# Hybrid layer: attention, LRU and convolution mixing, then routed experts

A Trainium2 kernel in raw Bass, and a series of changes to it. Each change is traced through the code, then its result is given.

The kernel normalises 256 tokens, projects them, mixes them through attention, LRU and convolution branches, adds the residual, and then applies experts chosen by a router. SP streams weights by DMA into eight `ring` places, each with its own `piece_in` semaphore; four places serve the mixing projections and all eight serve the experts. Experts run in quads of four items, each item being gate, up and down matrices in six halves, and `piece_used` tells SP when PE has finished with a place. PE multiplies into PSUM banks, ScalarE and VectorE evacuate them, and VectorE adds the combined outputs to `x_acc`. Explicit semaphores order all engines, and further quads run only when the router's table lists extra items.

## The inputs

The reference program's inputs, by name, type and shape:

~~~text
x: float32 [1, 256, 2048]
norm_mix: float32 [1, 2048]
w_in: float32 [1, 2048, 5376]
conv_a_w: float32 [1, 4, 768]
conv_a_b: float32 [1, 768]
lru_wa: float32 [1, 6, 128, 128]
lru_ba: float32 [1, 768]
lru_wx: float32 [1, 6, 128, 128]
lru_bx: float32 [1, 768]
lru_lam: float32 [1, 768]
conv_b_w: float32 [1, 3, 512]
q_norm: float32 [1, 128]
k_norm: float32 [1, 128]
mix_norm: float32 [1, 2048]
w_out: float32 [1, 2048, 2048]
norm_ffn: float32 [1, 2048]
w_router_group: float32 [1, 2048, 4]
b_router_group: float32 [1, 4]
w_router_expert: float32 [1, 2048, 32]
b_router_expert: float32 [1, 32]
w_gate: float32 [1, 32, 2048, 512]
w_up: float32 [1, 32, 2048, 512]
w_down: float32 [1, 32, 512, 2048]
~~~

## The kernel

This version passes the check below. Parts that the changes do not touch are left out, as marked.

~~~python
from contextlib import ExitStack
import numpy as np
import concourse.bass as bass
from concourse import mybir
F32 = mybir.dt.float32
F32R = mybir.dt.float32r
BF16 = mybir.dt.bfloat16
I32 = mybir.dt.int32
ALU = mybir.AluOpType
ACT = mybir.ActivationFunctionType
AX = mybir.AxisListType.X
P = 128
EPS = 1e-6
MASKED = -1e30
LRU_C = 8.0
def hymba_layer(nc, x, norm_mix, w_in, conv_a_w, conv_a_b, lru_wa, lru_ba, lru_wx, lru_bx, lru_lam,
                conv_b_w, q_norm, k_norm, mix_norm, w_out, norm_ffn, w_router_group, b_router_group,
                w_router_expert, b_router_expert, w_gate, w_up, w_down, out):
    _, SEQ, D = x.shape
    TILES = SEQ // P
    KC = D // P
    CONV_A, D_LRU = conv_a_w.shape[1:]
    CONV_B, D_CONV = conv_b_w.shape[1:]
    HA, HB = D_LRU // P, D_CONV // P
    HC = (w_in.shape[2] - 2 * D_LRU - 3 * D_CONV) // 3 // P
    NG = w_router_group.shape[2]
    NE = w_router_expert.shape[2]
    EG = NE // NG
    F = w_gate.shape[3]
    FC = F // P
    assert (TILES, KC, FC, HA, HB, HC) == (2, 16, 4, 6, 4, 6)
    PW = 256
    PIECE = KC * PW * 4
    MIX_RING, MOE_RING = 4, 8
    BLK_XA, BLK_GA, BLK_BG = 0, HA, 2 * HA
    BLK_CG, BLK_XB = BLK_BG + HB, BLK_BG + 2 * HB
    BLK_Q = BLK_BG + 3 * HB
    BLK_K, BLK_V = BLK_Q + HC, BLK_Q + 2 * HC
# ... lines 39 to 42 left out
    N_IN = len(order)
    N_OUT = D // PW
    N_MIX = N_IN + N_OUT
    S_XA, S_V, S_GA, S_XB, S_CG, S_BG = 6, 9, 12, 15, 17, 19
    Y_ORDER = (3, 0, 1, 2)
    PARTS = 6
    SLOTS = 32
    QI = 4
    QUADS = NE // QI
    XQ = 4
    NX = XQ * QI
    NI = NE + NX + QI
    H = KC // 2
    DB = D // 4
    x_t = x[0].rearrange("(t p) d -> t p d", p=P)
    out_t = out[0].rearrange("(t p) d -> t p d", p=P)
    w_in_p = w_in[0].rearrange("(c p) n -> p c n", p=P)
    w_out_p = w_out[0].rearrange("(c p) n -> p c n", p=P)
    w_gate_p = w_gate[0].rearrange("e (p c) f -> e p c f", c=KC)
    w_up_p = w_up[0].rearrange("e (p c) f -> e p c f", c=KC)
    w_down_p = w_down[0].rearrange("e (p c) n -> e p c n", c=FC)
    with ExitStack() as ctx:
        def sem(name):
            return ctx.enter_context(nc.semaphore(name))
        base = 16512
        def at(name, shape, dt, offset):
            return nc.alloc_sbuf_tensor_at(name, [P] + shape, dt, offset=base + offset)
        o_proj = 6 * PIECE + TILES * D * 4 + 2 * KC * SEQ * 4
        w_split = at("w_split", [4, 4, 2, PW], F32R, 4 * PIECE)
        w_hi, w_lo = w_split[:, :, :, 0, :], w_split[:, :, :, 1, :]
        ring_at = [i * PIECE for i in range(6)] + [o_proj + 16 * SEQ * 4 + i * PIECE for i in range(2)]
        ring = [at(f"ring{i}", [KC * PW], F32, ring_at[i]) for i in range(MOE_RING)]
        o = 6 * PIECE
        x_acc = at("x_acc", [TILES, D], F32, o)
        conv_a = at("conv_a", [HA, SEQ], F32, o)
        lru_u = at("lru_u", [HA, SEQ], F32, o + HA * SEQ * 4)
        o += TILES * D * 4
        hT = at("hT", [KC, 2, SEQ], F32R, o)
        hT_hi, hT_lo = hT[:, :, 0, :], hT[:, :, 1, :]
        y_parts = at("y_parts", [KC, 2, SEQ], F32R, o)
        y_hi, y_lo = y_parts[:, :, 0, :], y_parts[:, :, 1, :]
        x_exp = at("x_exp", [KC, QI * SLOTS], F32, o)
        y_item = at("y_item", [2, DB], F32, o + 8192)
        give = at("give", [2, TILES, P], F32, o + 12288)
        o += KC * SEQ * 4
        gate_sb = at("gate_sb", [F], F32, o)
        up_sb = at("up_sb", [F], F32, o + 2048)
        silu_sb = at("silu_sb", [FC, SLOTS], F32, o + 4096)
        hidT = at("hidT", [FC, SLOTS], F32, o + 4608)
        pick = at("pick", [TILES, QI, SLOTS], F32, o + 5120)
        pick_gate = at("pick_gate", [TILES, QI, SLOTS], F32, o + 6144)
        rank_item = at("rank_item", [TILES, NI], F32, o + 8192)
        gate_item = at("gate_item", [TILES, NI], F32, o + 8704)
        small = at("small", [640], F32, o + 9216)
        logitsT = at("logitsT", [SEQ], F32, o + 12288)
        chosen = at("chosen", [TILES, QI, SLOTS], F32, o + 13312)
        o += KC * SEQ * 4
        h_tok = at("h_tok", [TILES, D], F32, o)
        squares_x = at("squares_x", [TILES, D], F32, o + TILES * D * 4)
        proj = at("proj", [BLK_V, SEQ], F32, o)
        x2_perm = at("x2_perm", [TILES, KC, P], F32, o)
        lru_w = at("lru_w", [2, HA, P], F32, o + BLK_BG * SEQ * 4)
        lru_a = at("lru_a", [HA, SEQ], F32, o + BLK_BG * SEQ * 4)
# ... lines 106 to 118 left out
        ones = at("ones", [P], F32, o + 512)
        w_rt = at("w_rt", [KC, NG + NE], F32, o + 1024)
        o += 1024 + KC * (NG + NE) * 4
        before = at("before", [P], BF16, o)
        ones_b = at("ones_b", [P], BF16, o + 256)
# ... lines 124 to 126 left out
        prm = at("prm", [96], F32, o + 1280)
        gain_ffn = at("gain_ffn", [KC], F32, o + 1664)
        b_rt = at("b_rt", [NG + NE], F32, o + 1728)
        desc = at("desc", [12], F32, o + 1888)
        iota_e = at("iota_e", [NX + QI + NE], F32, o + 1952)
        tab = at("tab", [2 + NX], I32, o + 2176)
        c_eps = at("c_eps", [1], F32, o + 2272)
        lru_c = at("lru_c", [HA], F32, o + 2304)
        lru_t = at("lru_t", [3, HA], F32, o + 2336)
        ssq = at("ssq", [TILES, 12], F32, o + 2432)
        sel_b = at("sel_b", [TILES, NE], BF16, o + 2528)
        squares = at("squares", [TILES, PW], F32, o + 2688)
        gain_mix = at("gain_mix", [KC], F32, o + 2688 + 2048)
        table_scratch = at("table_scratch", [8], F32, o + 2688 + 2112)
        assert base + o + 2688 + 2144 <= 229344
        scores = [scores0, scores1, scores2]
        R_CA, R_CAB = 0, CONV_A * HA
        R_BA, R_BX, R_LAM = R_CAB + HA, R_CAB + 2 * HA, R_CAB + 3 * HA
        R_CB = R_LAM + HA
        R_MIX = R_CB + CONV_B * HB
        R_Q, R_K = R_MIX + KC, R_MIX + KC + 1
        R_FFN = R_K + 1
        R_ALL = R_FFN + KC
# ... lines 150 to 157 left out
        PARS = 16 * len(prm_sources)
        ROUTER_PARS = 16 * 5
        banks = ctx.enter_context(nc.psum_tensor("banks", [P, 8, 512], F32))
        bank = [banks[:, i, :] for i in range(8)]
        AUX = 4
        HEAD_ACT = (D // 2, D // 2 + D // 8)
# ... lines 164 to 167 left out
        lru_in, x_again, out_done = sem("lru_in"), sem("x_again"), sem("out_done")
        piece_in = [sem(f"piece_in{i}") for i in range(MOE_RING)]
        consts_ready = sem("consts_ready")
        hi_ready, lo_ready = sem("hi_ready"), sem("lo_ready")
# ... lines 172 to 197 left out
        x2_perm_ready = sem("x2_perm_ready")
        x2T_full, x2T_ready, x2T_used = sem("x2T_full"), sem("x2T_ready"), sem("x2T_used")
        logitsT_full, logitsT_ready = sem("logitsT_full"), sem("logitsT_ready")
        logits_full, e_ready, sub_ready = sem("logits_full"), sem("e_ready"), sem("sub_ready")
        sel_ready, rank_full = sem("sel_ready"), sem("rank_full")
        table_ready = sem("table_ready")
        piece_used = sem("piece_used")
        gate_folded, fold_full, further_done = sem("gate_folded"), sem("fold_full"), sem("further_done")
        gate_out, up_out = sem("gate_out"), sem("up_out")
        silu_ready, hid_ready = sem("silu_ready"), sem("hid_ready")
        y_out_act, y_out_dve = sem("y_out_act"), sem("y_out_dve")
        comb_full, acc_done = sem("comb_full"), sem("acc_done")
        gath_full, gath_out = sem("gath_full"), sem("gath_out")
        chosen_made, pick_ready, pick_gate_ready = sem("chosen_made"), sem("pick_ready"), sem("pick_gate_ready")
        give_full, give_ready = sem("give_full"), sem("give_ready")
        MOE_ORDER = [6, 7] + [(N_MIX + i) % MIX_RING for i in range(MIX_RING)] + [4, 5]
        MIX_USES = [len(range(i, N_MIX, MIX_RING)) for i in range(MIX_RING)] + [0] * 4
        PER_QUAD = PARTS * QI
        assert PER_QUAD % MOE_RING == 0
        def place_of(k, i):
            return MOE_ORDER[(PARTS * k + i) % MOE_RING]
        def piece_count(q, k, i):
            rounds = (PARTS * k + i) // MOE_RING + 1 + MIX_USES[place_of(k, i)]
            return q * (16 * PER_QUAD // MOE_RING) + 16 * rounds
        def half_place(q, k, part, h):
            return place_of(k, (part + 2 * h) if part < 2 else 4 + h)
        def half_landed(q, k, part, h):
            return piece_count(q, k, (part + 2 * h) if part < 2 else 4 + h)
        def half_order(q):
            return [(0, 0), (1, 0), (0, 1), (1, 1)]
        def piece_source(i, e):
            if i < 4:
                return (w_gate_p, w_up_p)[i % 2][e][:, (i // 2) * H:(i // 2 + 1) * H, :]
            return w_down_p[e][:, (i - 4) * (FC // 2):(i - 3) * (FC // 2), :]
        def first_quad(q):
            return isinstance(q, int) and q == 0
        def closing_quad(q):
            return isinstance(q, int) and q == QUADS - 1
        U_PRM = 0
        U_QK = 1
        U_Z = U_QK + HC
        U_LRU = U_Z + HC
        U_WT = U_LRU + HA
        U_PV = U_WT + HC
        U_YC = U_PV + HC // 2
        U_YA = U_YC + HC // 2
        U_YB = U_YA + HA // 2
        U_END = U_YB + HB // 2
        def aux(u):
            return bank[AUX + u % 4]
        def main_part(n):
            return banks[:, 2 * (n % 2):2 * (n % 2) + 2, 0:PW]
        def cross_part(n):
            return banks[:, 2 * (n % 2):2 * (n % 2) + 2, PW:2 * PW]
        def proj_place(n):
            if order[n] < BLK_V:
                return proj[:, order[n]:order[n] + 2, :]
            c0 = (order[n] - BLK_V) * P
            return v_tok[:, :, c0:c0 + PW]
        def y_block(c):
            return BLK_GA + c if c < HA + HB else BLK_Q + c - HA - HB
        Y_RUNS = {3: [(3, 12, 16)], 0: [(5, 0, 4)], 1: [(7, 4, 8)], 2: [(3, 10, 12), (8, 8, 10)]}
        block = ctx.enter_context(nc.Block())
        @block.sync
        def _(sp):
            for t in range(TILES):
                sp.dma_start(x_acc[:, t, :], x_t[t]).then_inc(x_in[t], 16)
            sp.dma_start(gain_rows[0:KC, :], norm_mix[0].rearrange("(c p) -> c p", p=P)).then_inc(gain_in, 16)
            def parameters():
                sp.wait_ge(consts_ready, 1)
                for r, src in prm_sources:
                    sp.dma_start(prm_rows[r:r + src.shape[0], :], src).then_inc(par_in, 16)
            def router_parameters():
# ... lines 271 to 273 left out
                sp.dma_start(b_rt[:, NG:], b_router_expert.to_broadcast([P, NE])).then_inc(router_in, 16)
                sp.dma_start(gain_ffn[:, :], norm_ffn[0].rearrange("(p c) -> p c", c=KC)).then_inc(router_in, 16)
                sp.wait_ge(hT_full, KC // 2)
                sp.dma_start(lru_w[:, 0], lru_wa[0].rearrange("h i j -> i h j")).then_inc(lru_in, 16)
                sp.dma_start(lru_w[:, 1], lru_wx[0].rearrange("h i j -> i h j")).then_inc(lru_in, 16)
            for n in range(N_MIX):
                if n >= MIX_RING:
                    sp.wait_ge(lo_ready, 4 * (n - MIX_RING) + 4)
                dst = ring[n % MIX_RING][:, :].rearrange("p (c n) -> p c n", c=KC)
                if n < N_IN:
                    src = w_in_p[:, :, order[n] * P:order[n] * P + PW]
                else:
                    src = w_out_p[:, :, (n - N_IN) * PW:(n - N_IN + 1) * PW]
                if n == 0:
                    for k in range(4):
                        sp.dma_start(dst[:, 4 * k:4 * k + 4, :], src[:, 4 * k:4 * k + 4, :]).then_inc(
                            head_w[k] if k < 3 else piece_in[0], 16)
                else:
                    sp.dma_start(dst, src).then_inc(piece_in[n % MIX_RING], 16)
                if n == 1:
                    parameters()
                if n == MIX_RING - 1:
                    router_parameters()
                if n == N_IN + 1:
                    sp.wait_ge(lru_out, 1)
                    for t in range(TILES):
                        sp.dma_start(x_acc[:, t, :], x_t[t]).then_inc(x_again, 16)
            def quad(q, n_extra=None):
                def item_pieces(k, e):
                    for i in range(PARTS):
                        m = PARTS * k + i
                        if first_quad(q) and m < 2:
                            sp.wait_ge(y_split, 4)
                        elif first_quad(q) and m < 6:
                            sp.wait_ge(lo_ready, 4 * (N_MIX - 6 + m) + 4)
                        elif first_quad(q) and m < 8:
                            sp.wait_ge(quarter_used, 4 * N_MIX)
                        else:
                            sp.wait_ge(piece_used, q * PER_QUAD + (m - MOE_RING + 1))
                        place = place_of(k, i)
                        src = piece_source(i, e)
                        sp.dma_start(ring[place][:, :].rearrange("p (c n) -> p c n", n=src.shape[2]),
                                     src).then_inc(piece_in[place], 16)
                for k in range(QI):
                    if n_extra is None:
                        item_pieces(k, q * QI + k)
                    else:
                        with sp.If(n_extra > (q - QUADS) * QI + k):
                            item_pieces(k, sp.value_load(tab[0:1, bass.ds((q - QUADS) * QI + (k + 2), 1)],
                                                         min_val=0, max_val=NE - 1))
            quad(0)
            with sp.Fori(1, QUADS - 1) as q:
                quad(q)
            quad(QUADS - 1)
            sp.wait_ge(table_ready, 1)
            n_extra = sp.value_load(tab[0:1, 0:1], min_val=0, max_val=NX - 1)
            with sp.If(n_extra > 0):
                with sp.Fori(QUADS, QUADS + XQ) as q:
                    with sp.If(n_extra > (q - QUADS) * QI):
                        quad(q, n_extra)
                sp.wait_ge(further_done, 1)
            for b in range(8):
                t, n = b // 4, b % 4
                sp.wait_ge(acc_done, (NE - 1) * 8 + (b + 1))
                sp.dma_start(out_t[t][:, n * DB:(n + 1) * DB], x_acc[:, t, n * DB:(n + 1) * DB]).then_inc(out_done, 16)
            sp.wait_ge(out_done, 16 * 8)
        @block.gpsimd
        def _(pool):
            steps = [0]
            def ordered(ins):
                steps[0] += 1
                ins.then_inc(pool_step, 1)
                pool.wait_ge(pool_step, steps[0])
# ... lines 347 to 371 left out
            for t in range(TILES):
                pool.wait_ge(rstd1_ready, t + 1)
                for k in range(2, 4):
                    d = slice(k * D // 4, (k + 1) * D // 4)
                    pool.tensor_scalar(h_tok[:, t, d], x_acc[:, t, d], ssq[:, t, 2:3], None,
                                       ALU.mult).then_inc(h_late, 1)
            def square_blocks(dst, src, ready):
                pool.tensor_tensor(dst, src, src, ALU.mult).then_inc(ready, 1)
# ... lines 380 to 383 left out
            for b in range(HC // 2):
                z = scores[b][:, 0]
                pool.wait_ge(aux_free, U_Z + 2 * b + 2)
                for part in (z[:, :, 0:P], z[:, :, 2 * P:3 * P]):
                    ins = pool.affine_select(out=part, in_=part, compare_op=ALU.is_gt, fill=MASKED,
                                             base=0, pattern=[[0, 2], [-1, P]], channel_multiplier=1)
                ins.then_inc(z_masked, 1)
# ... lines 391 to 412 left out
            for k in range(N_OUT):
                pool.wait_ge(proj_free, N_IN + k + 1)
                rows = slice(k * PW // KC, (k + 1) * PW // KC)
                for t in range(TILES):
                    ins = pool.tensor_copy(x2_perm[:, t, :, rows].rearrange("p c k -> p k c"),
                                           x_acc[:, t, k * PW:(k + 1) * PW].rearrange("p (k c) -> p k c", c=KC))
                ins.then_inc(x2_perm_ready, 1)
        @block.scalar
        def _(act):
            steps = [0]
            def ordered(ins):
                steps[0] += 1
                ins.then_inc(act_step, 1)
                act.wait_ge(act_step, steps[0])
            scratch_used = [0]
            def load_table(function):
                scratch_used[0] += 1
                act.activation(table_scratch[:, scratch_used[0] - 1:scratch_used[0]], c_eps[:, 0:1], function)
# ... lines 431 to 443 left out
            act.wait_ge(gain_full, 1)
            act.activation(gain_mix[:, :], bank[6][:, 0:KC], ACT.Copy).then_inc(gain_ready, 1)
            def hT_high(quarter):
                if quarter == 0:
# ... lines 448 to 454 left out
            def parameters():
                act.wait_ge(aux_full, U_PRM + 1)
                act.activation(prm[:, 0:R_ALL], aux(U_PRM)[:, 0:R_ALL], ACT.Copy).then_inc(aux_free, 1)
                act.wait_ge(aux_free, U_PRM + 1)
                ordered(act.activation(lru_t[:, 0, :], prm[:, R_LAM:R_LAM + HA], ACT.Abs))
                act.activation(lru_t[:, 1, :], lru_t[:, 0, :], ACT.Exp, scale=-1.0).then_inc(lam_exp, 1)
            def split_high(n, quarters=range(4)):
                if 0 in quarters and n > 0:
                    act.wait_ge(piece_in[n % MIX_RING], 16 * (n // MIX_RING + 1))
                for k in quarters:
                    g = 4 * n + k
                    if n == 0:
                        act.wait_ge(head_w[k] if k < 3 else piece_in[0], 16)
                    if g >= 4:
                        act.wait_ge(quarter_used, g - 3)
                    kk = k if n < N_IN else Y_ORDER[k]
                    src = ring[n % MIX_RING][:, kk * 4 * PW:(kk + 1) * 4 * PW].rearrange("p (c n) -> p c n", c=4)
                    act.activation(w_hi[:, k], src, ACT.Copy).then_inc(hi_ready, 1)
            def empty_projection(n):
                act.wait_ge(quarter_used, 4 * n + 4)
                act.activation(proj_place(n), cross_part(n), ACT.Copy).then_inc(cross_out, 1)
            def stick_scores(b):
                z = scores[b][:, 0]
                act.wait_ge(aux_full, U_Z + 2 * b + 1)
                act.activation(z[:, :, P:3 * P], aux(U_Z + 2 * b)[:, :].rearrange("p (h k) -> p h k", h=2),
                               ACT.Copy, scale=float(P) ** -0.5).then_inc(aux_free, 1)
                act.wait_ge(aux_full, U_Z + 2 * b + 2)
                act.activation(z[:, :, 0:P], aux(U_Z + 2 * b + 1)[:, 0:2 * P].rearrange("p (h k) -> p h k", h=2),
                               ACT.Copy, scale=float(P) ** -0.5).then_inc(aux_free, 1)
            def stick_exp(pairs):
                for b in pairs:
                    act.wait_ge(z_masked, b + 1)
                    ins = act.activation(scores[b][:, 1], scores[b][:, 0], ACT.Abs)
                ordered(ins)
                for b in pairs:
                    ins = act.activation(scores[b][:, 1], scores[b][:, 1], ACT.Exp, scale=-1.0)
                ordered(ins)
            def stick_log():
                for b in range(HC // 2):
                    act.activation(scores[b][:, 1], scores[b][:, 1], ACT.Ln, bias=1.0).then_inc(ln_ready, 1)
            def stick_weights(b):
                act.wait_ge(logw_ready, b + 1)
                act.activation(scores[b][:, 0], scores[b][:, 1], ACT.Exp).then_inc(w_ready, 1)
            def weights_transposed(h):
                act.wait_ge(aux_full, U_WT + h + 1)
                act.activation(scores[h // 2][:, 1, h % 2, :], aux(U_WT + h)[:, 0:3 * P], ACT.Copy).then_inc(aux_free, 1)
            def attention_out(b):
                act.wait_ge(aux_full, U_PV + b + 1)
                act.activation(proj[:, BLK_Q + 2 * b:BLK_Q + 2 * b + 2, :],
                               aux(U_PV + b)[:, :].rearrange("p (h k) -> p h k", h=2), ACT.Copy).then_inc(aux_free, 1)
# ... lines 505 to 512 left out
            def norm_log(uses, dst):
                for j, u in enumerate(uses):
                    act.wait_ge(aux_full, u + 1)
                    act.activation(dst[:, 2 * j:2 * j + 2, :], aux(u)[:, :].rearrange("p (h k) -> p h k", h=2),
                                   ACT.Ln, scale=1.0 / P, bias=c_eps[:, 0:1]).then_inc(aux_free, 1)
            def norm_exp(uses, dst):
                act.wait_ge(aux_free, uses[-1] + 1)
                for j in range(len(uses)):
                    d = dst[:, 2 * j:2 * j + 2, :]
                    act.activation(d, d, ACT.Exp, scale=-0.5).then_inc(rstd_ready, 1)
            def y_split_high(k):
                act.wait_ge(quarter_used, 4 * (N_IN - 1) + k + 1)
                for need, a, b in Y_RUNS[Y_ORDER[k]]:
                    act.wait_ge(y_norm, need)
                    moved = 4 * (k - Y_ORDER[k])
                    ins = act.activation(y_hi[:, a + moved:b + moved, :], proj[:, y_block(a):y_block(a) + b - a, :], ACT.Copy)
                ins.then_inc(y_hi_ready, 1)
# ... lines 530 to 634 left out
            def item_step(q, k):
                i = q * QI + k
                begins = first_quad(q) and k == 0
                act.wait_ge(piece_used, i * PARTS + half_order(q).index((0, 1)) + 1)
                if not begins:
                    act.wait_ge(fold_full, i)
                act.activation(gate_sb[:, :], b_gate[:, :], ACT.Copy).then_inc(gate_out, 1)
                act.wait_ge(gate_folded, i + 1)
                if not begins:
# ... lines 644 to 649 left out
                act.activation(give[:, k % 2], b_fold[:, 2 * P:4 * P].rearrange("p (t s) -> p t s", t=TILES),
                               ACT.Copy).then_inc(give_ready, 1)
                act.wait_ge(piece_used, i * PARTS + 6)
                act.activation(y_item[0:P // 2, k % 2, :], b_down[0:P // 2, :], ACT.Copy).then_inc(y_out_act, 1)
            def quad(q, n_extra=None):
                for k in range(QI):
                    if n_extra is None:
                        item_step(q, k)
                    else:
                        with act.If(n_extra > (q - QUADS) * QI + k):
                            item_step(q, k)
# ... lines 661 to 671 left out
        def _(dve):
            steps = [0]
            def ordered(ins):
                steps[0] += 1
                ins.then_inc(dve_step, 1)
                dve.wait_ge(dve_step, steps[0])
# ... lines 678 to 685 left out
            for t in range(TILES):
# ... lines 687 to 691 left out
                dve.wait_ge(ssq_ready, t + 1)
                dve.tensor_tensor(total, part[:, 0:1], part[:, 1:2], ALU.add).then_inc((head_sum, var_ready)[t], 1)
                dve.wait_ge((head_sum, var_ready)[t], 1)
                ordered(dve.tensor_scalar(var, total, 1.0 / D, EPS, ALU.mult, ALU.add))
# ... lines 696 to 701 left out
            for k in range(2):
                d = slice(k * D // 4, (k + 1) * D // 4)
                dve.tensor_scalar(h_tok[:, 1, d], x_acc[:, 1, d], ssq[:, 1, 2:3], None, ALU.mult).then_inc(h1_ready, 1)
            def hT_low(quarter):
                if quarter == 0:
# ... lines 707 to 737 left out
            def add_projection(n):
                dve.wait_ge(cross_out, n + 1)
                dve.tensor_tensor(proj_place(n), proj_place(n), main_part(n), ALU.add).then_inc(proj_free, 1)
# ... lines 741 to 766 left out
            def conv_a_heads(j):
                dve.wait_ge(proj_free, S_XA + j + 1)
                causal_conv(conv_a, proj, CONV_A, lambda j, h: R_CA + j * HA + h, R_CAB, range(2 * j, 2 * j + 2), 0,
                            BLK_XA).then_inc(conv_ready, 1)
# ... lines 771 to 789 left out
            def y_split_low(k):
                dve.wait_ge(y_hi_ready, k + 1)
                for _, a, b in Y_RUNS[Y_ORDER[k]]:
                    place = slice(a + 4 * (k - Y_ORDER[k]), b + 4 * (k - Y_ORDER[k]))
                    ins = dve.tensor_tensor(y_lo[:, place, :], proj[:, y_block(a):y_block(a) + b - a, :],
                                            y_hi[:, place, :].bitcast(F32), ALU.subtract)
                ins.then_inc(y_split, 1)
            def gated_conv(j):
                dve.wait_ge(proj_free, S_BG + 1 + j)
                b = 2 * j
                dve.tensor_tensor(proj[:, BLK_BG + b:BLK_BG + b + 2, :], proj[:, BLK_BG + b:BLK_BG + b + 2, :],
                                  proj[:, BLK_CG + b:BLK_CG + b + 2, :], ALU.mult).then_inc(yb_ready, 1)
            def residual(k):
                dve.wait_ge(quarter_used, 4 * (N_IN + k) + 4)
                if k == 0:
                    dve.wait_ge(x_again, 16 * TILES)
                dst = x_acc[:, :, k * PW:(k + 1) * PW]
                ordered(dve.tensor_tensor(dst, dst, main_part(N_IN + k), ALU.add))
                dve.tensor_tensor(dst, dst, cross_part(N_IN + k), ALU.add).then_inc(proj_free, 1)
# ... lines 809 to 880 left out
            TT = TILES
# ... lines 882 to 904 left out
            def over_g(a):
                return a.to_broadcast([P, TT, NG])
            def over_e(a):
                return a.unsqueeze(3).to_broadcast([P, TT, NG, EG])
# ... lines 909 to 958 left out
            def choose_gates(q):
                g = gate_item[:, :, bass.ds(q * QI, QI)]
                for t in range(TILES):
                    ins = dve.tensor_tensor(pick_gate[:, t], chosen[:, t],
                                            g[:, t].unsqueeze(2).to_broadcast([P, QI, SLOTS]), ALU.mult)
                ins.then_inc(pick_gate_ready, 1)
            choose(0, 1)
            ordered(dve.tensor_tensor(weight1, weight1, over_g(pg), ALU.mult))
# ... lines 967 to 973 left out
            M = NX + QI
            it = iota_e[:, NE:NE + M]
            by_item = it.unsqueeze(2).to_broadcast([P, M, NE])
            def by_expert(a):
                return a.unsqueeze(1).to_broadcast([P, M, NE])
# ... lines 979 to 989 left out
            def fill_table():
# ... lines 991 to 994 left out
                for k in range(1, XQ):
                    ordered(dve.scalar_tensor_tensor(ntab[:, 1:2], ntab[:, 0:1], float(QI * k), ntab[:, 1:2],
                                                     ALU.is_gt, ALU.add))
                dve.tensor_copy(tab[:, :], ntab[:, 0:2 + NX]).then_inc(table_ready, 1)
            def rank_further_items(t):
                ordered(dve.tensor_tensor(cr, by_item, by_expert(excl), ALU.subtract))
# ... lines 1001 to 1007 left out
            def gather_out(q):
                for b in range(4):
                    dve.wait_ge(gath_full, q * 4 + (b + 1))
                    if not first_quad(q) and b == 0:
                        dve.wait_ge(piece_used, q * PER_QUAD - 2)
                    dve.tensor_tensor(x_exp[:, 4 * b:4 * b + 4, :],
                                      b_gath[b % 2][:, :].rearrange("p (c s) -> p c s", c=4),
                                      gain_ffn[:, 4 * b:4 * b + 4].unsqueeze(2).to_broadcast([P, 4, P]),
                                      ALU.mult).then_inc(gath_out, 1)
            def accumulate(i, t):
                for n in range(4):
                    dve.wait_ge(comb_full, i * 8 + (4 * t + n + 1))
                    dst = x_acc[:, t, n * DB:(n + 1) * DB]
                    dve.tensor_tensor(dst, dst, b_comb[n][:, :], ALU.add).then_inc(acc_done, 1)
            def item_step(q, k, further_quad=False):
                i = q * QI + k
                begins = first_quad(q) and k == 0
                if not begins and not further_quad:
                    accumulate(i - 1, 0)
                    accumulate(i - 1, 1)
                dve.wait_ge(piece_used, i * PARTS + 4)
                if not begins:
                    dve.wait_ge(fold_full, i)
                dve.tensor_copy(up_sb[:, :], b_up[:, :]).then_inc(up_out, 1)
                dve.wait_ge(silu_ready, i + 1)
                if not begins:
                    dve.wait_ge(piece_used, i * PARTS)
                dve.wait_ge(fold_full, i + 1)
                dve.tensor_tensor(hidT[:, :, :], silu_sb[:, :, :],
                                  b_up_fold[:, 0:P].rearrange("p (f s) -> p f s", f=FC),
                                  ALU.mult).then_inc(hid_ready, 1)
                dve.wait_ge(piece_used, i * PARTS + 6)
                dve.tensor_copy(y_item[P // 2:P, k % 2, :], b_down[P // 2:P, :]).then_inc(y_out_dve, 1)
                if further_quad:
                    accumulate(i, 0)
                    accumulate(i, 1)
            def quad(q, n_extra=None):
                if n_extra is not None:
                    dve.wait_ge(give_full, q * QI)
                    choose(q, q + 1)
                    choose_gates(q)
                gather_out(q)
                if n_extra is None and not closing_quad(q):
                    choose(q + 1, q + 2)
                for k in range(QI):
                    if n_extra is None:
                        item_step(q, k)
                        if first_quad(q):
                            further[k]()
                    else:
                        with dve.If(n_extra > (q - QUADS) * QI + k):
                            item_step(q, k, True)
                if n_extra is None and not closing_quad(q):
                    dve.wait_ge(give_full, (q + 1) * QI)
                    choose_gates(q + 1)
# ... lines 1063 to 1075 left out
        def _(pe):
            def keep_clock(scratch, n):
                for _ in range(n):
                    pe.matmul(scratch[:, 0:P], ident[:, :], ident[:, :], start=True, stop=True)
            pe.wait_ge(consts_ready, 2)
            keep_clock(bank[7], 14)
            pe.wait_ge(gain_in, 16)
            pe.transpose(bank[6][:, 0:KC], gain_rows[0:KC, :], ident[0:KC, 0:KC]).then_inc(gain_full, 1)
            def transpose_h(t, k):
                if k < 2:
# ... lines 1086 to 1128 left out
            def pieces(first, last, kind):
                with pe.Fori(first, last, 2) as n:
                    piece(n, first % 2, kind)
                    piece(n + 1, (first + 1) % 2, kind)
            def use(u):
                if u >= 4:
                    pe.wait_ge(aux_free, u - 3)
                return aux(u)
            def sums(u, squares):
                for b in range(2):
                    ins = pe.matmul(use(u)[:, b * SEQ:(b + 1) * SEQ], ones[:, :], squares[:, b, :], start=True, stop=True)
                ins.then_inc(aux_full, 1)
            def yb_sums(j):
                pe.wait_ge(y_sq, (HC + HA) // 2 + j + 1)
                sums(U_YB + j, proj[:, BLK_CG + 2 * j:BLK_CG + 2 * j + 2, :])
# ... lines 1144 to 1147 left out
            def qk_sums(pairs):
                for j in pairs:
                    pe.wait_ge(qk_sq, j + 1)
                    sums(U_QK + j, temp[:, 2 * j:2 * j + 2, :])
# ... lines 1152 to 1161 left out
            def lru_gates(heads):
                for h in heads:
                    for g in range(2):
                        ins = pe.matmul(use(U_LRU + h)[:, g * SEQ:(g + 1) * SEQ], lru_w[:, g, h, :], conv_a[:, h, :],
                                        start=True, stop=True)
                    ins.then_inc(aux_full, 1)
# ... lines 1168 to 1213 left out
            NR = NG + NE
# ... lines 1215 to 1226 left out
            def logits(k):
                pe.wait_ge(x2T_ready, k + 1)
                for c in range(2):
                    ins = pe.matmul(logits_bank[0:NR, 0:SEQ], w_rt[:, 2 * k + c, :], x2T[:, k % 2, c, :],
                                    start=(k == 0 and c == 0), stop=(k == N_OUT - 1 and c == 1))
                ins.then_inc(x2T_used if k < N_OUT - 1 else logitsT_full, 1)
            pe.wait_ge(router_in, ROUTER_PARS)
            for k in range(N_OUT):
# ... lines 1235 to 1255 left out
            def outputs_written(i):
                pe.wait_ge(y_out_act, i)
                pe.wait_ge(y_out_dve, i)
            def combine(i, t, par):
                outputs_written(i + 1)
                pe.wait_ge(give_ready, i + 1)
                for n in range(4):
                    if t == 1:
                        pe.wait_ge(acc_done, i * 8 + n + 1)
                    elif not (isinstance(i, int) and i == 0):
                        pe.wait_ge(acc_done, i * 8 + n - 3)
                    rows = slice(SLOTS * n, SLOTS * (n + 1))
                    pe.matmul(b_comb[n][:, :], give[rows, par, t, :], y_item[rows, par, :],
                              start=True, stop=True).then_inc(comb_full, 1)
            def gather(q, blocks=range(4), further_quad=False):
                if first_quad(q):
                    pe.wait_ge(x2_perm_ready, N_OUT)
                pe.wait_ge(pick_ready, q + 1)
                if not first_quad(q):
                    pe.wait_ge(acc_done, (q * QI - (0 if further_quad else 1)) * 8)
                for b in blocks:
                    if not (first_quad(q) and b < 2):
                        pe.wait_ge(gath_out, q * 4 + (b - 1))
                    for c in range(4):
                        for t in range(TILES):
                            ins = pe.matmul(b_gath[b % 2][:, c * P:(c + 1) * P], x2_perm[:, t, 4 * b + c, :],
                                            pick[:, t].rearrange("p i s -> p (i s)"), start=(t == 0), stop=(t == 1))
                    ins.then_inc(gath_full, 1)
            def item_step(q, k, further_quad=False):
                i = q * QI + k
                begins = first_quad(q) and k == 0
                ends = closing_quad(q) and k == QI - 1
                defers = not begins and not further_quad
                cols = slice(SLOTS * k, SLOTS * (k + 1))
                def fold_part(part, to):
                    for f in range(FC):
                        ins = pe.matmul(to[:, f * SLOTS:(f + 1) * SLOTS],
                                        part[:, :].rearrange("p (k f) -> p f k", f=FC)[:, f, :], fold[:, :],
                                        start=True, stop=True)
                    return ins
                for step, (part, h) in enumerate(half_order(q)):
                    if begins and step == 2:
                        gather(q, range(2, 4))
                    weights = ring[half_place(q, k, part, h)]
                    pe.wait_ge(piece_in[half_place(q, k, part, h)], half_landed(q, k, part, h))
                    dst = (b_gate, b_up)[part]
                    if h == 0 and not begins:
                        pe.wait_ge((gate_out, up_out)[part], i)
                    for cc in range(H):
                        c = h * H + cc
                        j = c % 4
                        if k == 0 and part == 0 and j == 0:
                            pe.wait_ge(gath_out, q * 4 + (c // 4 + 1))
                        ins = pe.matmul(dst[SLOTS * j:SLOTS * (j + 1), :], x_exp[:, c, cols],
                                        weights[:, cc * F:(cc + 1) * F], start=(c < 4), stop=(c >= KC - 4))
                    ins.then_inc(piece_used, 1)
                    if step == 0 and defers:
                        if k == 0:
                            pe.wait_ge(gath_out, q * 4 + 4)
                        combine(i - 1, 0, (k - 1) % 2)
                    if step == 2 and defers:
                        combine(i - 1, 1, (k - 1) % 2)
                    if (part, h) == (0, 1):
                        pe.wait_ge(pick_gate_ready, q + 1)
                        if not begins:
                            pe.wait_ge(hid_ready, i)
                            pe.wait_ge(give_ready, i)
                        for t in range(TILES):
                            for n in range(4):
                                ins = pe.matmul(b_fold[SLOTS * n:SLOTS * (n + 1), (2 + t) * P:(3 + t) * P],
                                                pick_gate[:, t, k, :], ident[:, :], start=True, stop=True)
                        ins.then_inc(give_full, 1)
                        pe.wait_ge(gate_out, i + 1)
                        fold_part(gate_sb, b_fold).then_inc(gate_folded, 1)
                pe.wait_ge(up_out, i + 1)
                if defers:
                    pe.wait_ge(acc_done, i * 8 - 3)
                elif further_quad:
                    pe.wait_ge(acc_done, i * 8)
                if k == 0:
                    pe.wait_ge(gath_out, q * 4 + 4)
                fold_part(up_sb, b_up_fold).then_inc(fold_full, 1)
                if ends:
                    keep_clock(b_up, 3)
                pe.wait_ge(hid_ready, i + 1)
                if not begins:
                    outputs_written(i)
                for h in range(2):
                    weights = ring[half_place(q, k, 2, h)]
                    if ends and h == 1:
                        keep_clock(b_up, 6)
                    pe.wait_ge(piece_in[half_place(q, k, 2, h)], half_landed(q, k, 2, h))
                    for ff in range(FC // 2):
                        f = h * (FC // 2) + ff
                        for n in range(4):
                            ins = pe.matmul(b_down[SLOTS * n:SLOTS * (n + 1), :], hidT[:, f, :],
                                            weights[:, ff * D + n * DB:ff * D + (n + 1) * DB],
                                            start=(f == 0), stop=(f == FC - 1))
                    ins.then_inc(piece_used, 1)
                if further_quad:
                    combine(i, 0, k % 2)
                    combine(i, 1, k % 2)
            def quad(q, n_extra=None):
                if first_quad(q):
                    gather(q, range(2))
                else:
                    gather(q, further_quad=n_extra is not None)
                for k in range(QI):
                    if n_extra is None:
                        item_step(q, k)
                    else:
                        with pe.If(n_extra > (q - QUADS) * QI + k):
                            item_step(q, k, True)
            quad(0)
            with pe.Fori(1, QUADS - 1) as q:
                quad(q)
            quad(QUADS - 1)
            combine(NE - 1, 0, 1)
            combine(NE - 1, 1, 1)
            pe.wait_ge(table_ready, 1)
            n_extra = pe.value_load(tab[0:1, 0:1], min_val=0, max_val=NX - 1)
            with pe.If(n_extra > 0):
                with pe.Fori(QUADS, QUADS + XQ) as q:
                    with pe.If(n_extra > (q - QUADS) * QI):
                        quad(q, n_extra)
_INS = ['x', 'norm_mix', 'w_in', 'conv_a_w', 'conv_a_b', 'lru_wa', 'lru_ba', 'lru_wx', 'lru_bx', 'lru_lam',
        'conv_b_w', 'q_norm', 'k_norm', 'mix_norm', 'w_out', 'norm_ffn', 'w_router_group', 'b_router_group',
        'w_router_expert', 'b_router_expert', 'w_gate', 'w_up', 'w_down']
def kernel(**inputs):
# ... lines 1385 to 1388 left out
    for name in _INS:
        a = np.ascontiguousarray(inputs[name])
        arrays[f"in_{name}"] = a
        args.append(nc.dram_tensor(f"in_{name}", a.shape, mybir.dt.from_np(a.dtype), kind="ExternalInput").ap())
    args.append(nc.dram_tensor("out_0", inputs["x"].shape, F32, kind="ExternalOutput").ap())
    hymba_layer(nc, *args)
    r = _run(nc, [arrays], core_ids=[0])
    return r.results[0]["out_0"]
~~~

## The check

Each version is built for the chip and then run in the instruction-level simulator with its race detector on. The run must end, and the outputs must be finite and agree with the reference within bounds. A version can fail by a data race (a PSUM bank conflict among them), a semaphore race, a deadlock, NaN or inf, wrong values, a read of memory that it has not written, or a refusal by the build. The simulator fills memory that was never written with NaN and refuses most reads of bytes that still belong to an earlier tile.

## Change 1, to the kernel above

~~~diff
--- before.py
+++ after.py
@@ -70,8 +70,9 @@
         o_proj = 6 * PIECE + TILES * D * 4 + 2 * KC * SEQ * 4
         w_split = at("w_split", [4, 4, 2, PW], F32R, 4 * PIECE)
         w_hi, w_lo = w_split[:, :, :, 0, :], w_split[:, :, :, 1, :]
-        ring_at = [i * PIECE for i in range(6)] + [o_proj + 16 * SEQ * 4 + i * PIECE for i in range(2)]
+        ring_at = [(i - 1) % MIX_RING * PIECE for i in range(MIX_RING)] + [i * PIECE for i in (4, 5)] + [o_proj + 16 * SEQ * 4 + i * PIECE for i in range(2)]
         ring = [at(f"ring{i}", [KC * PW], F32, ring_at[i]) for i in range(MOE_RING)]
+        twin = [at(f"twin{j}", [2 * KC * PW], F32, ring_at[i]) for j, i in enumerate((6, 1, 3, 4))]
         o = 6 * PIECE
         x_acc = at("x_acc", [TILES, D], F32, o)
         conv_a = at("conv_a", [HA, SEQ], F32, o)
@@ -219,12 +220,27 @@
         def piece_count(q, k, i):
             rounds = (PARTS * k + i) // MOE_RING + 1 + MIX_USES[place_of(k, i)]
             return q * (16 * PER_QUAD // MOE_RING) + 16 * rounds
+        def twin_of(k, part):
+            return (3 * k + part) % (MOE_RING // 2)
         def half_place(q, k, part, h):
-            return place_of(k, (part + 2 * h) if part < 2 else 4 + h)
+            if first_quad(q):
+                return place_of(k, (part + 2 * h) if part < 2 else 4 + h)
+            return MOE_ORDER[2 * twin_of(k, part) + h]
         def half_landed(q, k, part, h):
-            return piece_count(q, k, (part + 2 * h) if part < 2 else 4 + h)
+            if first_quad(q):
+                return piece_count(q, k, (part + 2 * h) if part < 2 else 4 + h)
+            if h == 1:
+                return 16 * (PER_QUAD // MOE_RING + 1 + MIX_USES[half_place(q, k, part, h)])
+            return q * (16 * PER_QUAD // MOE_RING) + 16 * ((3 * k + part) // (MOE_RING // 2) + 1
+                                                           + MIX_USES[half_place(q, k, part, h)])
+        def apart(q, k, part):
+            return closing_quad(q) and k == QI - 1 and part == 2
+        def half_of(q, k, part, h):
+            if first_quad(q) or apart(q, k, part):
+                return ring[half_place(q, k, part, h)][:, :]
+            return twin[twin_of(k, part)][:, h * KC * PW:(h + 1) * KC * PW]
         def half_order(q):
-            return [(0, 0), (1, 0), (0, 1), (1, 1)]
+            return [(0, 0), (1, 0), (0, 1), (1, 1)] if first_quad(q) else [(0, 0), (0, 1), (1, 0), (1, 1)]
         def piece_source(i, e):
             if i < 4:
                 return (w_gate_p, w_up_p)[i % 2][e][:, (i // 2) * H:(i // 2 + 1) * H, :]
@@ -314,12 +330,27 @@
                         src = piece_source(i, e)
                         sp.dma_start(ring[place][:, :].rearrange("p (c n) -> p c n", n=src.shape[2]),
                                      src).then_inc(piece_in[place], 16)
+                def item_twins(k, e):
+                    for part, whole in enumerate((w_gate_p, w_up_p, w_down_p)):
+                        j = twin_of(k, part)
+                        width = F if part < 2 else D
+                        sp.wait_ge(piece_used, q * PER_QUAD + 2 * (3 * k + part) - 6)
+                        if apart(q, k, part):
+                            for h in range(2):
+                                place = MOE_ORDER[2 * j + h]
+                                sp.dma_start(ring[place][:, :].rearrange("p (c n) -> p c n", n=width),
+                                             piece_source(4 + h, e)).then_inc(piece_in[place], 16)
+                        else:
+                            sp.dma_start(twin[j][:, :].rearrange("p (c n) -> p c n", n=width),
+                                         whole[e]).then_inc(piece_in[MOE_ORDER[2 * j]], 16)
                 for k in range(QI):
-                    if n_extra is None:
+                    if first_quad(q):
                         item_pieces(k, q * QI + k)
+                    elif n_extra is None:
+                        item_twins(k, q * QI + k)
                     else:
                         with sp.If(n_extra > (q - QUADS) * QI + k):
-                            item_pieces(k, sp.value_load(tab[0:1, bass.ds((q - QUADS) * QI + (k + 2), 1)],
+                            item_twins(k, sp.value_load(tab[0:1, bass.ds((q - QUADS) * QI + (k + 2), 1)],
                                                          min_val=0, max_val=NE - 1))
             quad(0)
             with sp.Fori(1, QUADS - 1) as q:
@@ -1296,8 +1327,9 @@
                 for step, (part, h) in enumerate(half_order(q)):
                     if begins and step == 2:
                         gather(q, range(2, 4))
-                    weights = ring[half_place(q, k, part, h)]
-                    pe.wait_ge(piece_in[half_place(q, k, part, h)], half_landed(q, k, part, h))
+                    weights = half_of(q, k, part, h)
+                    if first_quad(q) or h == 0:
+                        pe.wait_ge(piece_in[half_place(q, k, part, h)], half_landed(q, k, part, h))
                     dst = (b_gate, b_up)[part]
                     if h == 0 and not begins:
                         pe.wait_ge((gate_out, up_out)[part], i)
@@ -1341,10 +1373,11 @@
                 if not begins:
                     outputs_written(i)
                 for h in range(2):
-                    weights = ring[half_place(q, k, 2, h)]
+                    weights = half_of(q, k, 2, h)
                     if ends and h == 1:
                         keep_clock(b_up, 6)
-                    pe.wait_ge(piece_in[half_place(q, k, 2, h)], half_landed(q, k, 2, h))
+                    if first_quad(q) or apart(q, k, 2) or h == 0:
+                        pe.wait_ge(piece_in[half_place(q, k, 2, h)], half_landed(q, k, 2, h))
                     for ff in range(FC // 2):
                         f = h * (FC // 2) + ff
                         for n in range(4):
~~~

Pairs ring places into `twin` buffers, loads and reads each later matrix through them under one semaphore, and splits only the last down matrix, with its own `half_landed` count. Two things are to be checked: whether the `piece_used` count in `item_twins` covers both halves' last readers, and whether the `h == 1` count equals what that place's `piece_in` reaches once its piece lands.

PE raises `piece_used` once per half, and in later quads a matrix's two halves follow each other; ScalarE's gate wait follows the new order, since it counts by `half_order(q).index((0, 1))`. Matrix m = 3k + part of quad q ends at 24q + 2m + 2. The matrix four earlier, which held the same twin, ended at 24q + 2m - 6, the number SP awaits. For quad 1 the first four waits are 18, 20, 22 and 24; quad 0's pieces 16 + 2j and 17 + 2j, last in twin j's places, end at 18 + 2j. The Trainium skill, "TensorE: Matmul & The Clock Gate", says matmuls complete in program order, so both halves' readers are done.

One DMA per twin adds 16 to `piece_in[MOE_ORDER[2 * j]]`, 48 per quad as in quad 0, so the `h == 0` wait is met and covers both halves.

`apart` holds at m = 11: twin 3, places 4 and 5. `piece_in[5]` gets 48 in quad 0, nothing from twins, and 16 from the split: 64. `half_landed` returns 16 * (3 + 1 + 0) = 64. `half_of` always returns the tensor that the DMA wrote, `ring` or `twin`.

Verdict: it passes the check.

Result: the version passed the check.

## Change 2, to the kernel above

~~~diff
--- before.py
+++ after.py
@@ -1297,7 +1297,8 @@
                     if begins and step == 2:
                         gather(q, range(2, 4))
                     weights = ring[half_place(q, k, part, h)]
-                    pe.wait_ge(piece_in[half_place(q, k, part, h)], half_landed(q, k, part, h))
+                    if first_quad(q) or h == 0:
+                        pe.wait_ge(piece_in[half_place(q, k, part, h)], half_landed(q, k, part, h))
                     dst = (b_gate, b_up)[part]
                     if h == 0 and not begins:
                         pe.wait_ge((gate_out, up_out)[part], i)
~~~

Limits PE's `piece_in` wait before the gate and up matmuls to the first quad and, in later quads, to `h == 0`. Two things are to be checked: whether the `piece_in` waits that remain still name the right count for each reused place, and whether each `h == 1` piece has landed in its `ring` place before PE reads it.

`piece_count` depends on `q`, `k` and `i` alone, and SP adds 16 to `piece_in[place]` for every piece whether PE waits or not. Quad 1's first gate half asks place 6 for 48 + 16 = 64, which is three pieces in quad 0 and one more. The down loop keeps both its waits. The remaining counts are right.

`N_MIX` is 29, so `MOE_ORDER[2]` is place 1, and quad 1's piece 2, the second gate half of item 0, goes to `ring1`. Seven mixing uses and three in quad 0 leave `piece_in[1]` at 160; this load raises it to 176. PE's last wait on it was for quad 0's piece 18, at 160, and at `(0, 1)` the wait is now skipped.

Before that matmul PE has awaited `piece_in[6]`, `piece_in[7]`, `gate_out`, `up_out` and `gath_out`, all raised by other DMAs or engines. Pieces 0 and 1 are issued ahead of piece 2, so their landing says nothing of piece 2. The read of `ring1` races with the DMA's write.

Verdict: it fails with a data race.

Result: the version failed with a data race.

~~~text
RaceCondition: Single-core race (core 0)
READ(ring1_51) without proper synchronization with prior op WRITE(ring1_51) that updates piece_in1 to 176, but this READ only waited on piece_in1 >= 160. The prior op is SDMA packets on HWDGE queue of SP (qSPDynamicHW) engines 0,1,2,3,4,5,6,7,8,9,10,11,12,13,14,15 (#80 on engine 0).
Prior Instruction I-275 :  SP DMACopy out=[dt.float32@ring1_51_set:[[4096, 128], [1, 4096]], R64[SP_bcreg0_lo:SP_bcreg0_hi]] in=[dt.float32@in_w_gate_set:R[SP_tmp_273][[8192, 128], [1, 4096]], R64[SP_bcreg0_lo:SP_bcreg0_hi]] queue=qSPDynamicHW mode=Copy oob_is_err=True cce_op=AluOpType.bypass single_packet=False ant_dge_precooked=True  update:S[piece_in1]+=16
[cut]
~~~

## Change 3, to the kernel above

~~~diff
--- before.py
+++ after.py
@@ -1316,7 +1316,7 @@
                     if step == 2 and defers:
                         combine(i - 1, 1, (k - 1) % 2)
                     if (part, h) == (0, 1):
-                        pe.wait_ge(pick_gate_ready, q + 1)
+                        pe.wait_ge(gate_out, i + 1)
                         if not begins:
                             pe.wait_ge(hid_ready, i)
                             pe.wait_ge(give_ready, i)
~~~

Replaces PE's `pick_gate_ready` wait before the `give` matmuls with a wait on `gate_out` for the current item. Two things are to be checked: whether `choose_gates` has finished writing `pick_gate` for quad `q` before those matmuls read it, and whether ScalarE can raise `gate_out` to `i + 1` without anything PE issues after this wait.

For `k == 0` and `part == 0` PE executes `pe.wait_ge(gath_out, q * 4 + (c // 4 + 1))`, and at c = 12, still ahead of the `give` matmuls, this asks for 4q + 4. VectorE raises `gath_out` in `gather_out(q)`. `choose_gates(q + 1)` ends `quad(q)`, ahead of the next `gather_out`; in further quads `choose_gates(q)` stands directly before it. For quad 0, the kernel's PE awaited `pick_gate_ready` of 1 before raising `fold_full`, which VectorE awaits in `item_step(0, 0)`. Since `quad(0)` issues no gates for itself, they precede `gather_out(0)`. VectorE's queue is strict FIFO (the Trainium skill, "PSUM — Partial Sum Buffer"), so `pick_gate` is written in every quad.

ScalarE raises `gate_out` to i + 1 after `piece_used` reaches 6i + 3 and, past the first item, `fold_full` reaches i. PE's third half of the item has just raised the first, and the previous item's `fold_part(up_sb, b_up_fold)` raised the second. Item i's `give` copy comes after the `gate_out` copy in ScalarE's stream, so ScalarE needs nothing behind PE's new wait.

Verdict: it passes the check.

Result: the version passed the check.
